# A change to a kernel

A Trainium2 kernel in Tile. Each change is traced through the code before it is run; then its result is given, and at the end why.

## The inputs

From the reference program:

~~~python
D_MODEL = 1024
BATCH = 1
SEQ = 256
DEPTH = 2
D_FF = 2816
NORM_EPS = 1e-6
FFN_RES_WEIGHT = 0.5
GM_WIDTH = 512
GM_GROUPS = 4
GM_CHUNK = 128
RET_HEADS = 4
RET_DK = 64
RET_DV = 128
RET_CHUNK = 128
NSA_HEADS = 8
NSA_KV = 2
NSA_REP = NSA_HEADS // NSA_KV
NSA_DH = 64
CMP_LEN = 32
CMP_STRIDE = 16
CMP_HIDDEN = 128
SLC_BLOCK = 64
N_SELECT = 16
WINDOW = 512
Q_BLOCK = 128
N_NSA_BRANCH = 3
N_MIXERS = 3
MIX_WIDTH = 512
IN_SPLITS = (GM_WIDTH, GM_WIDTH, RET_HEADS * RET_DK, RET_HEADS * RET_DK, RET_HEADS * RET_DV, RET_HEADS * RET_DV, NSA_HEADS * NSA_DH, 6 * NSA_KV * NSA_DH, N_NSA_BRANCH * NSA_HEADS)
D_IN = sum(IN_SPLITS)
BIG = 1e9
NEG = -1e30
kernel_name = 'hybrid_gmlp_retention_nsa_macaron'
_first_inputs = setup_inputs
_narrow_inputs = setup_inputs
~~~

The reference program's inputs, by name, type and shape:

~~~text
x: float32 [1, 256, 1024]
ffn1_norm: float32 [2, 1024]
ffn1_w1: float32 [2, 1024, 5632]
ffn1_w2: float32 [2, 2816, 1024]
mix_norm: float32 [2, 1024]
w_in: float32 [2, 1024, 3864]
gm_ln_g: float32 [2, 512]
gm_ln_b: float32 [2, 512]
gm_ws: float32 [2, 4, 128, 128]
gm_bs: float32 [2, 4, 128]
ret_gn_g: float32 [2, 512]
ret_gn_b: float32 [2, 512]
cmp_pos: float32 [2, 2, 32, 64]
cmp_w1: float32 [2, 2, 2048, 128]
cmp_w2: float32 [2, 2, 128, 64]
w_branch_out: float32 [2, 3, 512, 1024]
w_merge_gate: float32 [2, 1024, 3072]
b_merge_gate: float32 [2, 3072]
w_o: float32 [2, 1024, 1024]
ffn2_norm: float32 [2, 1024]
ffn2_w1: float32 [2, 1024, 5632]
ffn2_w2: float32 [2, 2816, 1024]
final_norm: float32 [1024]
~~~

## The kernel

This version passes the check below.

~~~python
from contextlib import ExitStack
import concourse.bass as bass
import concourse.tile as tile
from concourse import mybir
from concourse._compat import with_exitstack
F32 = mybir.dt.float32
F32R = mybir.dt.float32r
AF = mybir.ActivationFunctionType
ALU = mybir.AluOpType
AX = mybir.AxisListType
L = 2
D = 1024
T = 256
FF = 2816
NJ = FF // 128
EPS = 1e-6
NEG = -1e30
GC = 0.7978845608028654
GS = 0.21145921592590802
W2_SPLIT = (8, 8, 6)
SLOT = 1024
AHEAD = 2
FFN_SPLIT = 7
MIX_SPLIT = 5
HID = (2, 4, 5, 7)
WIDE = 7
W1_WIDE = 1
W1_WIDE_END = 22
WARM = 12
WAIT_NORM = 3.0
WAIT_POW = 1.0
WAIT_FIRST = 16.0
WAIT_FOLD = 3.0
WAIT_CMP = 7.0
WAIT_COPY = 0.5
WAIT_SCORE = 4.5
WAIT_PT = 3.5
WAIT_CB = 8.0
WAIT_GN = 3.5
WAIT_LN = 6.0
WAIT_GMLP = 10.0
def _pieces():
    w1 = [(8, 128)] * (2 * NJ)
    w2 = [(k, 128) for k in W2_SPLIT] * 8
    win = [(8, 128)] * 4 + [(3, 280), (3, 280), (2, 280)] + [(8, 128)] * 12 + [(4, 256)] * 8 + [(8, 128)] * 8
    merge = [(8, 128)] * (24 + 8 + 4)
    return (w1 + w2 + win + merge + [(8, 128)] * 8 + w1 + w2) * L
@with_exitstack
def tile_hybrid_block(
    ctx: ExitStack,
    tc: tile.TileContext,
    w: bass.AP,
    x: bass.AP,
    norms: bass.AP,
    gn: bass.AP,
    bmg: bass.AP,
    lnp: bass.AP,
    bs: bass.AP,
    wst: bass.AP,
    cw2: bass.AP,
    cpos: bass.AP,
    c_sq: bass.AP,
    c_alibi: bass.AP,
    c_decay: bass.AP,
    c_cmp: bass.AP,
    c_vm: bass.AP,
    out: bass.AP,
):
    nc = tc.nc
    PSUM = bass.MemoryType.PSUM
    const = ctx.enter_context(tc.tile_pool(name="const", bufs=1))
    ring = ctx.enter_context(tc.tile_pool(name="ring", bufs=1))
    act = ctx.enter_context(tc.tile_pool(name="act", bufs=1))
    ps = ctx.enter_context(tc.tile_pool(name="ps", bufs=1, space=PSUM))
    ctx.enter_context(tc.manual_schedule(engines={mybir.EngineType.PE}))
    uid = [0]
    def nm(s):
        uid[0] += 1
        return f"{s}_{uid[0]}"
    def ctile(shape, src, eng, name, bufs=1):
        t = const.tile(shape, F32, tag=name, name=nm(name), bufs=bufs)
        eng.dma_start(t, src)
        return t
    def s8(dt=F32R):
        return act.tile([128, 2, 4, 256], dt, tag="s8", name=nm("s8"), bufs=6)
    def flat8(dt=F32):
        t = s8(dt)
        return [t[:, i].rearrange("p a b -> p (a b)") for i in range(2)]
    def x16():
        return act.tile([128, 2, 8, 256], F32R, tag="xhl", name=nm("xhl"), bufs=2)
    def t2(tag="t2", bufs=6):
        return act.tile([128, 512], F32, tag=tag, name=nm(tag), bufs=bufs)
    def small(n, tag="small", bufs=22):
        return act.tile([128, n], F32, tag=tag, name=nm(tag), bufs=bufs)
    def pmm():
        return ps.tile([128, 512], F32, tag="mm", name=nm("mm"), bufs=2)
    def psc():
        return ps.tile([128, 512], F32, tag="sc", name=nm("sc"), bufs=3)
    def pso():
        return ps.tile([128, 512], F32, tag="o", name=nm("o"), bufs=1)
    def pms():
        return ps.tile([128, 512], F32, tag="ms", name=nm("ms"), bufs=2)
    V = nc.vector
    S = nc.scalar
    G = nc.gpsimd
    clk = [0.0]
    sides = []
    def mm(o, lhsT, rhs, start, stop):
        nc.tensor.matmul(o, lhsT=lhsT, rhs=rhs, start=start, stop=stop)
        n = 1
        for d in rhs.shape[1:]:
            n *= d
        if lhsT.dtype == F32R:
            clk[0] += max(n / 2400.0, 0.107) + 0.0025
        else:
            clk[0] += max(4 * n / 2400.0, 0.214)
    def transpose(o, i):
        nc.tensor.transpose(o, i, ident)
        clk[0] += 0.109
    class Side:
        def __init__(self, gen):
            self.gen, self.wake, self.done = gen, clk[0], False
        def ready(self):
            w_ = self.wake
            return w_() if callable(w_) else clk[0] >= w_
        def step(self):
            try:
                d = next(self.gen)
                self.wake = d if callable(d) else clk[0] + d
            except StopIteration:
                self.done = True
                sides.remove(self)
    def side(gen):
        sd = Side(gen)
        sd.kind = gen.__name__
        sides.append(sd)
        return sd
    def run_sides():
        for sd in list(sides):
            if not sd.done and sd.ready():
                sd.step()
    def finish(cond, *kinds):
        while not cond():
            n = 0
            for sd in list(sides):
                if cond():
                    return
                if not sd.done and (not kinds or sd.kind in kinds) and (not callable(sd.wake) or sd.wake()):
                    sd.step()
                    n += 1
            assert n
    woff = [0]
    specs = _pieces()
    pool_lo = [8]
    queue = []
    def issue(cuts=1, between=None):
        kn, n = specs[len(queue)]
        raw = ring.tile([128, SLOT], F32, tag="raw", name=nm("raw"), bufs=3)
        hl = ring.tile([128, 2, SLOT], F32R, tag="hl", name=nm("hl"), bufs=4)
        hi, lo = hl[:, 0], hl[:, 1]
        o, m = woff[0], kn * n
        woff[0] += 128 * m
        src = w[o:o + 128 * m].rearrange("(p f) -> p f", p=128)
        for c in range(cuts):
            if between:
                between(c)
            s_ = slice(c * m // cuts, (c + 1) * m // cuts)
            nc.sync.dma_start(raw[:, s_], src[:, s_])
            S.copy(hi[:, s_], raw[:, s_])
            cut = m if cuts > 1 else (kn * pool_lo[0] // 8) * n
            for e, a, b in ((V, s_.start, min(cut, s_.stop)), (G, max(cut, s_.start), s_.stop)):
                if a < b:
                    e.tensor_tensor(out=lo[:, a:b], in0=raw[:, a:b], in1=hi[:, a:b].bitcast(F32), op=ALU.subtract)
        w3 = hl[:, :, :m].rearrange("p c (k n) -> p c k n", n=n)
        queue.append([w3[:, :, k] for k in range(kn)])
    used = [0]
    def piece(kn, n, cuts=1, between=None, ahead=AHEAD):
        if between:
            issue(cuts, between)
        i = used[0]
        while len(queue) < len(specs) and len(queue) <= i + ahead:
            issue({1: 4, 2: 2}.get(len(queue), 1))
        used[0] += 1
        assert specs[i] == (kn, n)
        r, queue[i] = queue[i], None
        return r
    def mm_feat(o, wk, ak, first, last):
        n = len(wk)
        for i in range(n):
            wh, wl = wk[i][:, 0], wk[i][:, 1]
            ah, al = ak[i][:, 0], ak[i][:, 1]
            mm(o, lhsT=wh, rhs=ah, start=first and i == 0, stop=False)
            mm(o, lhsT=wh, rhs=al, start=False, stop=False)
            mm(o, lhsT=wl, rhs=ah, start=False, stop=last and i == n - 1)
            yield
    def mm_wide(o, wk, ak, first, last):
        n = len(wk)
        for i in range(n):
            mm(o.rearrange("p (a b) -> p a b", a=2), lhsT=wk[i][:, 0], rhs=ak[i], start=first and i == 0, stop=False)
            mm(o[:, 0:256], lhsT=wk[i][:, 1], rhs=ak[i][:, 0], start=False, stop=last and i == n - 1)
            yield
    def mm_pair(os_, wks, ak):
        n = len(ak)
        for i0, i1 in ((0, n - 2), (n - 2, n)):
            for o, wk in zip(os_, wks):
                yield from mm_feat(o, wk[i0:i1], ak[i0:i1], i0 == 0, i1 == n)
    def mm_tok(o, wk, ak, half, first, last):
        n = len(wk)
        t = slice(half * 128, half * 128 + 128)
        for i in range(n):
            wh, wl = wk[i][:, 0], wk[i][:, 1]
            ah, al = ak[i][:, 0], ak[i][:, 1]
            mm(o, lhsT=ah[:, t], rhs=wh, start=first and i == 0, stop=False)
            mm(o, lhsT=ah[:, t], rhs=wl, start=False, stop=False)
            mm(o, lhsT=al[:, t], rhs=wh, start=False, stop=last and i == n - 1)
            yield
    C = {}
    BF = mybir.dt.bfloat16
    g_norm = const.tile([128, 7, 8], F32, tag="gnorm", name="gnorm")
    nc.scalar.dma_start(g_norm, norms)
    xall = const.tile([128, 8, 256], F32, tag="x", name="x")
    xs = [xall[:, k] for k in range(8)]
    ones = const.tile([128, 128], F32, tag="ones", name="ones")
    G.memset(ones, 1.0)
    mhalf = const.tile([128, 4], F32, tag="mhalf", name="mhalf")
    G.memset(mhalf, -0.5)
    S.activation(mhalf[:, 2:4], mhalf[:, 0:2], AF.Copy)
    def warm(n):
        wp = pso()
        for i in range(n):
            nc.tensor.matmul(wp[:, 0:128], lhsT=ones, rhs=ones, start=True, stop=True)
    warm(WARM)
    def norm_begin(i):
        st = {"i": i, "n": 0, "q": []}
        if i < 6:
            hl = x16()
            st["h"], st["l"] = hl[:, 0], hl[:, 1]
            st["a"] = [hl[:, :, k] for k in range(8)]
        st["acc"] = act.tile([128, 256], F32, tag="acc", name=nm("acc"), bufs=1)
        return st
    def norm_tile(st, k, late=False):
        if st["i"] < 6:
            g = g_norm[:, st["i"], k:k + 1]
            S.activation(st["h"][:, k], xs[k], AF.Copy, scale=g)
            V.scalar_tensor_tensor(st["l"][:, k], xs[k], g, st["h"][:, k].bitcast(F32), op0=ALU.mult, op1=ALU.subtract)
        if late:
            return
        square(st, k)
    def square(st, k):
        last = st["n"] == 7 and st["i"] > 0
        if st["n"] == 0:
            G.tensor_tensor(out=st["acc"], in0=xs[k], in1=xs[k], op=ALU.mult)
        else:
            q = act.tile([128, 256], F32, tag="sq", name=nm("sq"), bufs=2)
            if last and st["i"] < 6:
                S.activation(q, xs[k], AF.Square)
            else:
                (V if last else G).tensor_tensor(out=q, in0=xs[k], in1=xs[k], op=ALU.mult)
            if last and st["i"] == 6:
                st["sq"] = q
            else:
                (V if last else G).tensor_tensor(out=st["acc"], in0=st["acc"], in1=q, op=ALU.add)
        st["n"] += 1
    def norm_col(st):
        p = pms()
        parts = [st["acc"]] + ([st["sq"]] if "sq" in st else [])
        for h in range(2):
            for n, t in enumerate(parts):
                mm(p[:, h:h + 1], lhsT=t[:, h * 128:h * 128 + 128], rhs=ones[:, 0:1], start=n == 0, stop=n == len(parts) - 1)
        c = small(2, "col", 2)
        V.tensor_scalar(c, p[:, 0:2], 1.0 / D, EPS, op0=ALU.mult, op1=ALU.add)
        r = small(2, "rcol", 2)
        G.tensor_tensor(out=r, in0=c, in1=mhalf[:, 0:2], op=ALU.pow)
        return r
    def norm_end(st, d0=WAIT_NORM, d1=WAIT_POW):
        yield d0
        r = norm_col(st)
        yield d1
        q = pms()
        for h in range(2):
            transpose(q[:, h * 128:h * 128 + 128], r[:, h:h + 1].to_broadcast([128, 128]))
        st["r"], st["R"] = r, q[:, 0:256]
        if st["i"] < 6:
            st["R"] = act.tile([128, 256], F32, tag="R", name=nm("R"), bufs=2)
            V.tensor_copy(st["R"], q[:, 0:256])
        for f in st["q"]:
            f()
    def when_scaled(st, f):
        if "R" in st:
            f()
        else:
            st["q"].append(f)
    def scaled(st):
        return lambda: "R" in st
    def x_update(d, p, nst):
        for i in range(0, p.shape[-1], 256):
            V.scalar_tensor_tensor(xs[d], p[:, i:i + 256], 0.5, xs[d], op0=ALU.mult, op1=ALU.add)
        norm_tile(nst, d)
    def ffn(st, nxt, first=False, load=None):
        hs = []
        t4 = []
        def evac(j, p):
            R2 = st["R"][:, None, :].to_broadcast([128, 2, 256])
            if j % 4 == 0:
                t4[:] = [s8()]
            h4, l4 = t4[0][:, 0], t4[0][:, 1]
            t, u = t2(), t2()
            t3 = t.rearrange("p (a b) -> p a b", a=2)
            if isinstance(p, list):
                for n in range(2):
                    S.copy(t3[:, n], p[n][:, 256:512])
                    V.tensor_tensor(out=t3[:, n], in0=p[n][:, 0:256], in1=t3[:, n], op=ALU.add)
                V.tensor_tensor(out=t3, in0=t3, in1=R2, op=ALU.mult)
            elif isinstance(p, tuple):
                for n in range(2):
                    V.tensor_tensor(out=t3[:, n], in0=p[n][:, 0:256], in1=st["R"], op=ALU.mult)
            else:
                V.tensor_tensor(out=t3, in0=p.rearrange("p (a b) -> p a b", a=2), in1=R2, op=ALU.mult)
            S.activation(u[:, 0:256], t[:, 0:256], AF.Silu)
            V.tensor_tensor(out=u[:, 256:512], in0=u[:, 0:256], in1=t[:, 256:512], op=ALU.mult)
            S.copy(h4[:, j % 4], u[:, 256:512])
            V.tensor_tensor(out=l4[:, j % 4], in0=u[:, 256:512], in1=h4[:, j % 4].bitcast(F32), op=ALU.subtract)
            hs.append(t4[0][:, :, j % 4])
        for j in range(NJ):
            if j == 4:
                pool_lo[0] = FFN_SPLIT
                if load is not None:
                    side(loads(load))
            wide = W1_WIDE <= j < W1_WIDE_END if not first else 4 <= j < W1_WIDE_END
            p = [pmm(), psc()] if wide else pmm() if j % 2 == 0 else psc()
            if wide:
                for half in range(2):
                    yield from mm_wide(p[half], piece(8, 128), st["a"], True, True)
                when_scaled(st, lambda j=j, p=p: evac(j, p))
                continue
            if j == 0 and not first:
                wks = [piece(8, 128), piece(8, 128)]
                p = (p, psc())
                yield from mm_pair([p[0][:, 0:256], p[1][:, 0:256]], wks, st["a"])
            for half in range(2):
                if j == 0 and not first:
                    break
                if first and j == 0 and half == 0:
                    def xload(c):
                        nc.sync.dma_start(xall[:, 2 * c:2 * c + 2], x[:, 2 * c:2 * c + 2])
                        for k in (2 * c, 2 * c + 1):
                            norm_tile(st, k, True)
                    wk = piece(8, 128, 4, xload)
                    for k in range(8):
                        square(st, k)
                else:
                    wk = piece(8, 128)
                yield from mm_feat(p[:, half * 256:half * 256 + 256], wk, st["a"], True, True)
            when_scaled(st, lambda j=j, p=p: evac(j, p))
        if len(hs) < NJ:
            finish(scaled(st))
        pool_lo[0] = 8
        nst = norm_begin(nxt)
        for d in range(8):
            p = pmm()
            f, o = (mm_wide, p) if d < WIDE else (mm_feat, p[:, 0:256])
            k = 0
            for n in W2_SPLIT:
                wk = piece(n, 128)
                yield from f(o, wk, hs[k:k + n], k == 0, k + n == NJ)
                k += n
            x_update(d, o, nst)
        side(norm_end(nst))
        return nst
    def gelu2(z, o, n):
        q = t2()[:, :n]
        S.activation(q, z, AF.Square, scale=GS)
        V.scalar_tensor_tensor(q, q, 1.0, z, op0=ALU.add, op1=ALU.mult)
        S.activation(q, q, AF.Tanh, scale=GC)
        V.scalar_tensor_tensor(o, q, 1.0, z, op0=ALU.add, op1=ALU.mult)
    P = {}
    def loads(l):
        yield 0.0
        if l == 0:
            C["alibi"] = const.tile([128, 8, 256], BF, tag="alibi", name="alibi")
            tmp = s8(F32)
            for i in range(2):
                nc.sync.dma_start(tmp[:, i], c_alibi[:, 4 * i:4 * i + 4])
                G.tensor_copy(C["alibi"][:, 4 * i:4 * i + 4], tmp[:, i])
            C["decay"] = ctile([128, 4, 256], c_decay, nc.sync, "decay")
            C["ccmp"] = ctile([128, 2, 2, 4, 2, 16], c_cmp, nc.sync, "ccmp")
            V.tensor_tensor(out=fold, in0=ident[:, 0:30], in1=ident[:, 30:60], op=ALU.add)
            C["vm"] = ctile([128, 8], c_vm, nc.sync, "vm")
        P["lng"] = ctile([128, 2, 512], lnp[l:l + 1].to_broadcast([128, 2, 512]), nc.sync, "lng")
        P["bsb"] = ctile([128, 4, 128], bs[l:l + 1].to_broadcast([128, 4, 128]), nc.sync, "bsb")
        P["wt"] = ctile([128, 4, 128], wst[:, l], nc.sync, "wt")
        for g in range(4):
            G.tensor_tensor(out=P["wt"][:, g], in0=P["wt"][:, g], in1=tri, op=ALU.mult)
        P["w2c"] = ctile([128, 192], cw2[:, l], nc.sync, "w2c")
        P["pos"] = ctile([128, 2, 16], cpos[:, l], nc.sync, "pos")
        P["gnc"] = ctile([128, 2, 4], gn[:, l], nc.sync, "gnc")
        P["bm"] = ctile([128, 24], bmg[:, l], nc.sync, "bm")
        V.tensor_scalar(P["bm"], P["bm"], 0.5, None, op0=ALU.mult)
    def mixer(l, st, nxt):
        a = st["a"]
        lng, bsb, wt, w2c, pos, gnc, bm = (P[k] for k in ("lng", "bsb", "wt", "w2c", "pos", "gnc", "bm"))
        alibi, decay, ccmp, vm = (C[k] for k in ("alibi", "decay", "ccmp", "vm"))
        Xs = [t[:, 0:960].rearrange("p (k c n) -> p k c n", c=2, n=30) for t in flat8(F32R)]
        QT = x16()
        QS = QT[:, 0].rearrange("p (g j) t -> p g j t", g=2)
        tb = s8(F32).rearrange("p i a b -> p (i a) b")
        QZa = tb[:, 0:4].rearrange("p (b v) t -> p b v t", b=2)
        QZ = [QZa[:, b] for b in range(2)]
        kTr = [tb[:, 4], tb[:, 5]]
        vr = [tb[:, 6:8].rearrange("p a b -> p (a b)"), t2("vr2", 1)]
        for z in QZ:
            G.memset(z[0:64, 1], 0.0)
            G.memset(z[64:128, 0], 0.0)
        dd, AT0 = flat8()
        AT1, sg = flat8()
        vls, gus = flat8()
        yns = dd.rearrange("p (i a) -> p i a", i=2)
        dd = dd.rearrange("p (i v t) -> p i v t", i=2, v=2)
        sg = sg.rearrange("p (h t) -> p h t", h=4)
        ATs = [AT0, AT1]
        VZ = [QT[:, 1, 4 * i:4 * i + 4].rearrange("p a b -> p (a b)").rearrange("p (k b c d) -> p k b c d", k=2, b=2, c=4) for i in range(2)]
        for z in VZ:
            G.memset(z.bitcast(F32)[:, :, :, 1:3], 0.0)
        KK = act.tile([128, 2, 2, 528], F32R, tag="ks", name=nm("ks"), bufs=1)
        G.memset(KK.bitcast(F32)[:, :, :, 0:16], 0.0)
        KS = [KK[:, 0], KK[:, 1]]
        HX = act.tile([128, 4, 2, 16], F32, tag="hx", name=nm("hx"), bufs=1)
        G.memset(HX, 0.0)
        VC = t2("vc", 1).rearrange("p (j c) -> p j c", j=4)
        yh, yl, yt, ms = {}, {}, {}, []
        ev = set()
        def new_y(b):
            yt[b] = s8()
            yh[b], yl[b] = yt[b][:, 0], yt[b][:, 1]
        new_y(1)
        def has(*names):
            return lambda: all(n in ev for n in names)
        def mirror(lo, hi):
            yield WAIT_COPY
            f = KK.bitcast(F32)
            nc.sync.dma_start(f[64:128, :, 0, lo:hi], f[0:64, :, 0, lo:hi])
            nc.sync.dma_start(f[0:64, :, 1, lo:hi], f[64:128, :, 1, lo:hi])
            ev.add(f"k{lo}")
        def split_k(src, lo, hi):
            for v in range(2):
                s_ = slice(v * 64, v * 64 + 64)
                S.copy(KS[0][s_, v, lo:hi], src(v)[s_])
                V.tensor_tensor(out=KS[1][s_, v, lo:hi], in0=src(v)[s_], in1=KS[0][s_, v, lo:hi].bitcast(F32), op=ALU.subtract)
            side(mirror(lo, hi))
        cT = t2()
        def compress():
            hid = []
            yield has("cT")
            c3 = cT.rearrange("p (i t) -> p i t", i=2)
            for v in range(2):
                nc.sync.dma_start(dd[0:64, :, v], c3[v * 64:v * 64 + 64])
                nc.sync.dma_start(dd[64:128, :, v, 0:255], c3[v * 64:v * 64 + 64, :, 1:256])
            for i in range(2):
                X = t2()[:, 0:480]
                X4 = X.rearrange("p (k v n) -> p k v n", k=16, v=2)
                for v in range(2):
                    for hf in range(2):
                        V.tensor_tensor(out=X4[:, 8 * hf:8 * hf + 8, v],
                                        in0=dd[:, i, v, 16 * hf:16 * hf + 240].rearrange("p (n s) -> p s n", s=16)[:, 0:16:2],
                                        in1=pos[:, i, 8 * hf:8 * hf + 8, None].to_broadcast([128, 8, 15]), op=ALU.add)
                Xk = X.rearrange("p (k n) -> p k n", n=30)
                S.copy(Xs[i][:, :, 0], Xk)
                V.tensor_tensor(out=Xs[i][:, :, 1], in0=Xk, in1=Xs[i][:, :, 0].bitcast(F32), op=ALU.subtract)
            for i in range(2):
                yield has(f"c1{i}")
                pc = t2()[:, 0:256]
                S.copy(pc[0:60], pcs[i][0:60, 0:256])
                yield WAIT_FOLD
                p = pms()
                for c in range(2):
                    mm(p[:, 0:30], lhsT=pc[0:60, c * 128:c * 128 + 128], rhs=fold[0:60], start=c == 0, stop=c == 1)
                h = small(64, "hid", 2)
                V.tensor_copy(h[:, 0:30], p[:, 0:30])
                gelu2(h[:, 0:30], h[:, 32:62], 30)
                hid.append(h[:, 32:62])
            for v in range(2):
                V.tensor_scalar(HX[:, :, v, 0:15], hid[1][:, None, v * 15:v * 15 + 15].to_broadcast([128, 4, 15]), 0.5, None, op0=ALU.mult)
            yield WAIT_CMP
            p = pms()
            mm(p[:, 0:30], lhsT=w2c[:, 0:128], rhs=hid[0], start=True, stop=True)
            kc = small(32, "hid", 2)
            V.tensor_scalar(kc[:, 0:30], p[:, 0:30], 0.5, None, op0=ALU.mult)
            split_k(lambda v: kc[:, v * 15:v * 15 + 15], 0, 15)
            p = pms()
            mm(p[:, 0:64], lhsT=HX.rearrange("p j g n -> p (j g n)"), rhs=w2c[:, 128:192], start=True, stop=True)
            V.tensor_tensor(out=VC.rearrange("p j (g d) -> p (j g) d", d=64), in0=p[:, None, 0:64].to_broadcast([128, 8, 64]),
                            in1=vm[:, :, None].to_broadcast([128, 8, 64]), op=ALU.mult)
            new_y(0)
            ev.add("cmp")
        pcs = []
        def hidden(n):
            i, hf = n // 2, n % 2
            if hf == 0:
                pcs.append(pms())
            wk = piece(8, 128)
            for k in range(8):
                mm(pcs[i][0:60, 0:256].rearrange("p (c n) -> p c n", c=2), lhsT=Xs[i][:, 8 * hf + k].rearrange("p c n -> p (c n)"), rhs=wk[k],
                   start=hf == 0 and k == 0, stop=hf == 1 and k == 7)
                yield
            if hf:
                ev.add(f"c1{i}")
        gate = []
        os, scs = {}, {}
        def unit(qt, g):
            qs = slice(qt * 128, qt * 128 + 128)
            nk = 128 * (qt + 1)
            if g == 0:
                scs[qt] = act.tile([128, 128], F32, tag="scc", name=nm("scc"), bufs=2)
            sc4 = scs[qt].rearrange("p (j g n) -> p j g n", j=4, g=2)
            Ps = []
            prev = {(0, 1): "t00", (1, 0): "t01", (1, 1): "t10"}.get((qt, g))
            for j in range(4):
                if j == 1 and prev:
                    yield has(prev)
                q_ = QS[:, g, j, qs]
                if qt == 0:
                    p = psc()
                    for i in range(2):
                        mm(p[:, 0:288].rearrange("p (b n) -> p b n", b=2), lhsT=q_, rhs=KS[i][:, g, 0:512].rearrange("p (b n) -> p b n", b=2)[:, :, 0:144],
                           start=i == 0, stop=i == 1)
                    sv = [p[:, 16:144], p[:, 160:288]]
                else:
                    p, p2 = psc(), psc()
                    for i in range(2):
                        mm(p[:, 0:272], lhsT=q_, rhs=KS[i][:, g, 0:272], start=i == 0, stop=i == 1)
                    for i in range(2):
                        mm(p2[:, 0:256], lhsT=q_, rhs=KS[i][:, g, 272:528], start=i == 0, stop=i == 1)
                    sv = [p[:, 16:272], p2[:, 0:256]]
                Pt = act.tile([128, 2, 256], F32, tag="P", name=nm("P"), bufs=5)
                mx = small(2)
                sm = small(2)
                for b in range(2):
                    V.tensor_tensor_reduce(out=Pt[:, b, 0:nk], in0=sv[b], in1=alibi[:, g * 4 + j, 256 - nk:256], scale=1.0,
                                           scalar=-3e38, op0=ALU.add, op1=ALU.max, accum_out=mx[:, b:b + 1])
                V.tensor_tensor(out=sc4[:, j, g], in0=p[:, 0:16], in1=ccmp[:, 0, qt, j, g], op=ALU.add)
                V.tensor_scalar(mx, mx, -1.0, None, op0=ALU.mult)
                for b in range(2):
                    S.activation(Pt[:, b, 0:nk], Pt[:, b, 0:nk], AF.Exp, bias=mx[:, b:b + 1], accum_out=sm[:, b:b + 1])
                cf = small(2)
                V.reciprocal(cf, sm)
                V.tensor_tensor(out=cf, in0=cf, in1=gate[qt][:, g * 4 + j, 1:3], op=ALU.mult)
                V.tensor_scalar(Pt[:, 0, 0:nk], Pt[:, 0, 0:nk], cf[:, 0:1], None, op0=ALU.mult)
                S.activation(Pt[:, 1, 0:nk], Pt[:, 1, 0:nk], AF.Copy, scale=cf[:, 1:2])
                Ps.append(Pt)
                yield WAIT_SCORE
            ev.add(f"s{qt}{g}")
            yield 2.5
            if g == 0:
                if qt == 1:
                    yield has("yc0")
                os[qt] = pso()
            o = os[qt]
            banks = [(b, kb) for b in range(2) for kb in range(qt + 1)]
            PT = {}
            def pv(n):
                b, kb = banks[n]
                ph, pl = PT.pop(n)
                vh, vl_ = (VZ[i][:, kb, b, 2 * g:2 * g + 2].rearrange("p c d -> p (c d)") for i in range(2))
                mm(o, lhsT=vh, rhs=ph, start=g == 0 and n == 0, stop=False)
                mm(o, lhsT=vl_, rhs=ph, start=False, stop=False)
                mm(o, lhsT=vh, rhs=pl, start=False, stop=False)
            for n, (b, kb) in enumerate(banks):
                pt = psc()
                for j in range(4):
                    transpose(pt[:, j * 128:j * 128 + 128], Ps[j][:, b, kb * 128:kb * 128 + 128])
                ph = act.tile([128, 512], F32R, tag="ph", name=nm("ph"), bufs=2)
                pl = act.tile([128, 512], F32R, tag="pl", name=nm("pl"), bufs=1)
                S.copy(ph, pt)
                V.tensor_tensor(out=pl, in0=pt, in1=ph.bitcast(F32), op=ALU.subtract)
                PT[n] = (ph, pl)
                if n == len(banks) - 1:
                    ev.add(f"t{qt}{g}")
                yield WAIT_PT
                pv(n)
            ev.add(f"u{qt}{g}")
        def cmp_branch(qt):
            yield has(f"s{qt}0", f"s{qt}1")
            sc = scs[qt]
            s3 = sc.rearrange("p (h n) -> p h n", n=16)
            mx = small(8)
            V.tensor_reduce(out=mx, in_=s3, axis=AX.X, op=ALU.max)
            V.tensor_tensor(out=s3, in0=s3, in1=mx[:, :, None].to_broadcast([128, 8, 16]), op=ALU.subtract)
            S.activation(sc, sc, AF.Exp)
            yield 2.0
            V.tensor_tensor(out=sc, in0=sc, in1=ccmp[:, 1, qt].rearrange("p j g n -> p (j g n)"), op=ALU.mult)
            sm = small(8)
            V.tensor_reduce(out=sm, in_=s3, axis=AX.X, op=ALU.add)
            V.tensor_scalar(sm, sm, 1e-30, None, op0=ALU.max)
            V.reciprocal(sm, sm)
            V.tensor_tensor(out=sm.rearrange("p (j g) -> p g j", g=2), in0=sm.rearrange("p (j g) -> p g j", g=2),
                            in1=gate[qt][:, :, 0].rearrange("p (g j) -> p g j", g=2), op=ALU.mult)
            V.tensor_tensor(out=s3, in0=s3, in1=sm[:, :, None].to_broadcast([128, 8, 16]), op=ALU.mult)
            yield WAIT_CB
            p = pms()
            transpose(p[:, 0:128], sc)
            ct = act.tile([128, 128], F32, tag="sct", name=nm("sct"), bufs=1)
            S.copy(ct, p[:, 0:128])
            yield 3.0
            yield has(f"u{qt}0", f"u{qt}1", "yalloc")
            o = os[qt]
            for j in range(4):
                mm(o[:, j * 128:j * 128 + 128], lhsT=VC[:, j], rhs=ct, start=False, stop=j == 3)
            qs = slice(qt * 128, qt * 128 + 128)
            o3 = o.rearrange("p (j t) -> p j t", j=4)
            S.copy(yh[2][:, :, qs], o3)
            V.tensor_tensor(out=yl[2][:, :, qs], in0=o3, in1=yh[2][:, :, qs].bitcast(F32), op=ALU.subtract)
            ev.add(f"yc{qt}")
        def attention():
            yield has("cmp", "q", "k0", "k16", "v")
            yield 4.0
            for qt in range(2):
                for g in range(2):
                    side(unit(qt, g))
                    yield has(f"s{qt}{g}")
                side(cmp_branch(qt))
        def retention():
            yield has("qr", "kr")
            yield 2.0
            AT = []
            for b in range(2):
                for jb in range(2):
                    ni = 256 - 128 * jb
                    p = pms()
                    p3 = p[:, 0:2 * ni].rearrange("p (h i) -> p h i", h=2)
                    mm(p3, lhsT=kTr[b][:, jb * 128:jb * 128 + 128], rhs=QZ[b][:, :, jb * 128:256], start=True, stop=True)
                    A3 = ATs[b][:, 512 * jb:512 * jb + 2 * ni].rearrange("p (h i) -> p h i", h=2)
                    V.tensor_tensor(out=A3, in0=p3, in1=decay[:, 2 * b:2 * b + 2, 0:ni], op=ALU.mult)
                    AT.append(A3)
                    yield 2.5
            yield has("vr", "cmp")
            yield 1.5
            for it in range(2):
                o = pms()
                for h in range(4):
                    for jb in range(it + 1):
                        mm(o[:, h * 128:h * 128 + 128], lhsT=AT[2 * (h // 2) + jb][:, h % 2, (it - jb) * 128:(it - jb) * 128 + 128],
                           rhs=vr[jb][:, h * 128:h * 128 + 128], start=jb == 0, stop=jb == it)
                stt = small(24, "bn", 2)
                mv = small(8)
                mv3 = mv.rearrange("p (h c) -> p h c", c=2)
                for h in range(4):
                    V.bn_stats(stt[:, h * 6:h * 6 + 6], o[:, h * 128:h * 128 + 128])
                    V.bn_aggr(mv3[:, h], stt[:, h * 6:h * 6 + 6])
                rs = small(8)
                V.tensor_scalar(rs[:, 0:4], mv3[:, :, 1], EPS, None, op0=ALU.add)
                G.tensor_tensor(out=rs[:, 4:8], in0=rs[:, 0:4], in1=mhalf, op=ALU.pow)
                yn = yns[:, it]
                yield WAIT_GN
                for h in range(4):
                    V.tensor_scalar(yn[:, h * 128:h * 128 + 128], o[:, h * 128:h * 128 + 128], mv3[:, h, 0:1], rs[:, 4 + h:5 + h],
                                    op0=ALU.subtract, op1=ALU.mult)
            yield 7.0
            yield has("sg")
            yield 2.0
            for it in range(2):
                yn = yns[:, it]
                p = pms()
                y = t2()
                ts_ = slice(it * 128, it * 128 + 128)
                for h in range(4):
                    hs = slice(h * 128, h * 128 + 128)
                    transpose(p[:, hs], yn[:, hs])
                for h in range(4):
                    hs = slice(h * 128, h * 128 + 128)
                    S.activation(y[:, hs], p[:, hs], AF.Identity, scale=gnc[:, 0, h:h + 1], bias=gnc[:, 1, h:h + 1])
                y3 = y.rearrange("p (h t) -> p h t", h=4)
                V.tensor_tensor(out=y3, in0=y3, in1=sg[:, :, ts_], op=ALU.mult)
                S.activation(yh[1][:, :, ts_], y3, AF.Copy, scale=0.5)
                V.scalar_tensor_tensor(yl[1][:, :, ts_], y3, 0.5, yh[1][:, :, ts_].bitcast(F32), op0=ALU.mult, op1=ALU.subtract)
            mt = s8(F32)
            ms.extend([mt[:, 0], mt[:, 1]])
            new_y(2)
            ev.update(("yb", "yalloc"))
        u2 = {}
        vl = []
        def gv_evac(c):
            def f(p):
                for h in range(2):
                    S.activation(vls[:, 512 * h + c * 256:512 * h + c * 256 + 256], p[:, h * 256:h * 256 + 256], AF.Copy, scale=st["r"][:, h:h + 1])
                if c:
                    side(gv_norm())
            return f
        def gv_norm():
            yield 0.0
            v2 = [vls[:, 512 * h:512 * h + 512] for h in range(2)]
            for h in range(2):
                gelu2(v2[h], v2[h], 512)
            yield 3.0
            mvs, rss = [], []
            for h in range(2):
                stt = small(6, "bn", 2)
                mv = small(2)
                V.bn_stats(stt, v2[h])
                V.bn_aggr(mv, stt)
                rs = small(2)
                V.tensor_scalar(rs[:, 0:1], mv[:, 1:2], 4 * EPS, None, op0=ALU.add)
                G.tensor_tensor(out=rs[:, 1:2], in0=rs[:, 0:1], in1=mhalf[:, 0:1], op=ALU.pow)
                mvs.append(mv)
                rss.append(rs)
            yield WAIT_LN
            for h in range(2):
                V.tensor_scalar(v2[h], v2[h], mvs[h][:, 0:1], rss[h][:, 1:2], op0=ALU.subtract, op1=ALU.mult)
                G.tensor_tensor(out=v2[h], in0=v2[h], in1=lng[:, 0], op=ALU.mult)
                G.tensor_tensor(out=v2[h], in0=v2[h], in1=lng[:, 1], op=ALU.add)
                vl.append(v2[h])
            ev.add("gv")
        def gmlp(g, z):
            yield lambda: 0 in yh and "gv" in ev
            yield WAIT_GMLP
            q = pms()
            for n in range(2):
                mm(q[:, n * 128:n * 128 + 128], lhsT=vl[n][:, g * 128:g * 128 + 128], rhs=wt[:, g], start=True, stop=True)
            y = t2()
            V.tensor_tensor(out=y[:, 0:256].rearrange("p (n t) -> p n t", n=2), in0=q[:, 0:256].rearrange("p (n t) -> p n t", n=2),
                            in1=bsb[:, g:g + 1].to_broadcast([128, 2, 128]), op=ALU.add)
            V.scalar_tensor_tensor(y[:, 256:512], y[:, 0:256], 0.5, z, op0=ALU.mult, op1=ALU.mult)
            S.copy(yh[0][:, g], y[:, 256:512])
            V.tensor_tensor(out=yl[0][:, g], in0=y[:, 256:512], in1=yh[0][:, g].bitcast(F32), op=ALU.subtract)
            ev.add(f"ya{g}")
        side(compress())
        side(attention())
        side(retention())
        def feat(n, f, pair=False, after=None):
            for j in range(0, n, 2):
                p = pmm()
                if pair:
                    p = (p[:, 0:256], psc()[:, 0:256])
                    wks = [piece(8, 128), piece(8, 128)]
                    yield from mm_pair(p, wks, a)
                    when_scaled(st, lambda p=p: f(0, p))
                    return
                else:
                    for i in range(2):
                        wk = piece(8, 128)
                        yield from mm_feat(p[:, i * 256:i * 256 + 256], wk, a, True, True)
                        if after is not None and after + j + i in HID:
                            yield from hidden(HID.index(after + j + i))
                when_scaled(st, lambda j=j, p=p: f(j, p.rearrange("p (a b) -> p a b", a=2)))
        def R2():
            return st["R"][:, None, :].to_broadcast([128, 2, 256])
        def tok(cuts, n, f):
            if n > 256:
                ps_ = [psc(), pmm()]
                k = 0
                for m in cuts:
                    wk = piece(m, n)
                    for i in range(m):
                        for h in range(2):
                            yield from mm_tok(ps_[h][:, 0:n], wk[i:i + 1], a[k:k + 1], h, k == 0, k == 7)
                        k += 1
                for h in range(2):
                    when_scaled(st, lambda h=h: f(h, ps_[h]))
            else:
                wk = []
                for i, m in enumerate(cuts):
                    wk += piece(m, n, ahead=min(AHEAD, 3 - i))
                p = pmm()
                for h in range(2):
                    yield from mm_tok(p[:, h * n:h * n + n], wk, a, h, True, True)
                when_scaled(st, lambda: f(p))
        def f_c(i, o):
            for n in range(2):
                V.tensor_tensor(out=cT[:, n * 256:n * 256 + 256], in0=o[n], in1=st["R"], op=ALU.mult)
            ev.add("cT")
        def f_qr(j, o):
            for v in range(2):
                s_ = slice(v * 64, v * 64 + 64)
                V.tensor_tensor(out=QZa[s_, :, v], in0=o[s_], in1=R2()[s_], op=ALU.mult)
            ev.add("qr")
        def f_k(j, o):
            kf = t2()
            V.tensor_tensor(out=kf.rearrange("p (a b) -> p a b", a=2), in0=o, in1=R2(), op=ALU.mult)
            split_k(lambda v: kf, 16, 528)
        def f_v(h, p):
            t = t2()
            S.activation(t[:, 0:280], p[:, 0:280], AF.Copy, scale=st["r"][:, h:h + 1])
            t4 = t[:, 0:256].rearrange("p (b c d) -> p b c d", b=2, c=2)
            for b in range(2):
                S.copy(VZ[0][:, h, b, 0:4:3], t4[:, b])
                V.tensor_tensor(out=VZ[1][:, h, b, 0:4:3], in0=t4[:, b], in1=VZ[0][:, h, b, 0:4:3].bitcast(F32), op=ALU.subtract)
            gt = small(24, "gate", 2)
            S.activation(gt, t[:, 256:280], AF.Tanh, scale=0.5)
            V.tensor_scalar(gt, gt, 0.5, 0.5, op0=ALU.mult, op1=ALU.add)
            gate.append(gt.rearrange("p (h b) -> p h b", b=3))
            if h:
                ev.add("v")
        def f_q(j, o):
            qf = t2()
            q3 = qf.rearrange("p (a b) -> p a b", a=2)
            V.scalar_tensor_tensor(q3, o, 0.125, R2(), op0=ALU.mult, op1=ALU.mult)
            ql = act.tile([128, 2, 256], F32R, tag="ql", name=nm("ql"), bufs=1)
            for v in range(2):
                s_ = slice(v * 64, v * 64 + 64)
                S.copy(QS[s_, v, j:j + 2], q3[s_])
                V.tensor_tensor(out=ql[s_], in0=q3[s_], in1=QS[s_, v, j:j + 2].bitcast(F32), op=ALU.subtract)
            f = QS.bitcast(F32)
            nc.sync.dma_start(f[64:128, 0, j:j + 2], ql.bitcast(F32)[0:64])
            nc.sync.dma_start(f[0:64, 1, j:j + 2], ql.bitcast(F32)[64:128])
            if j == 2:
                ev.add("q")
        def f_kr(b, o):
            V.tensor_tensor(out=tb[:, 4:6], in0=o, in1=R2(), op=ALU.mult)
            ev.add("kr")
        def f_vr(c):
            def f(p):
                for h in range(2):
                    S.activation(vr[h][:, c * 256:c * 256 + 256], p[:, h * 256:h * 256 + 256], AF.Copy, scale=st["r"][:, h:h + 1])
                if c:
                    ev.add("vr")
            return f
        def f_g(j, o):
            z, t = t2(), t2()
            V.tensor_tensor(out=z.rearrange("p (a b) -> p a b", a=2), in0=o, in1=R2(), op=ALU.mult)
            S.activation(t, z, AF.Tanh, scale=0.5)
            V.scalar_tensor_tensor(sg[:, j:j + 2].rearrange("p a b -> p (a b)"), t, 1.0, z, op0=ALU.add, op1=ALU.mult)
            if j == 2:
                ev.add("sg")
        def f_u(g, o):
            z = t2()
            V.tensor_tensor(out=z.rearrange("p (a b) -> p a b", a=2), in0=o, in1=R2(), op=ALU.mult)
            gu = gus[:, 256 * g:256 * g + 512]
            gelu2(z, gu, 512)
            side(gmlp(g, gu[:, 0:256]))
            side(gmlp(g + 1, gu[:, 256:512]))
        yield from feat(2, f_c, True)
        yield from feat(2, f_k)
        yield from tok((3, 3, 2), 280, f_v)
        pool_lo[0] = MIX_SPLIT
        yield from feat(4, f_q, after=0)
        yield from feat(2, f_qr, after=4)
        yield from feat(2, f_kr, after=6)
        for c in range(2):
            yield from tok((4, 4), 256, gv_evac(c))
        for c in range(2):
            yield from tok((4, 4), 256, f_vr(c))
        yield from feat(4, f_u)
        yield from feat(4, f_g)
        def gates(idx):
            p = pmm()
            for n, i in enumerate(idx):
                wk = piece(8, 128)
                yield from mm_feat(p[:, n * 256:n * 256 + 256], wk, a, True, True)
            t = t2("tg", 2)
            V.tensor_tensor(out=t.rearrange("p (a b) -> p a b", a=2), in0=p.rearrange("p (a b) -> p a b", a=2), in1=R2(), op=ALU.mult)
            for n, i in enumerate(idx):
                h = t[:, n * 256:n * 256 + 256]
                S.activation(h, h, AF.Tanh, scale=0.5, bias=bm[:, i:i + 1])
            return t
        def outs(pairs, wks, alloc=pmm):
            p = alloc()
            for n, (b, d) in enumerate(pairs):
                yield from mm_feat(p[:, n * 256:n * 256 + 256], wks[n], [yt[b][:, :, k] for k in range(4)], True, True)
            return p
        mv_ = []
        t_prev = yield from gates((0, 8))
        for d in range(8):
            if d < 7:
                t_next = yield from gates((d + 1, d + 9))
            if d == 0:
                finish(has("ya0", "ya1", "ya2", "ya3", "yb"), "retention", "gmlp", "gv_norm")
                mv_.extend(m.rearrange("p a b -> p (a b)") for m in ms)
            wk = piece(8, 128)
            p = yield from outs(((0, d), (1, d)), (wk[0:4], wk[4:8]))
            u = t2()
            V.scalar_tensor_tensor(u, t_prev, 1.0, p, op0=ALU.add, op1=ALU.mult)
            G.tensor_tensor(out=ms[d // 4][:, d % 4], in0=u[:, 0:256], in1=u[:, 256:512], op=ALU.add)
            t_prev = t_next
        t_prev = yield from gates((16, 17))
        mx_ = {}
        def split_mix(d, n):
            src = mv_[d // 4][:, d % 4 * 256:(d % 4 + n) * 256]
            h = mx_["h"][:, d:d + n].rearrange("p a b -> p (a b)")
            S.copy(h, src)
            V.tensor_tensor(out=mx_["l"][:, d:d + n].rearrange("p a b -> p (a b)"), in0=src, in1=h.bitcast(F32), op=ALU.subtract)
        for d in range(0, 8, 2):
            if d < 6:
                t_next = yield from gates((d + 18, d + 19))
            if d == 4:
                mx_["t"] = x16()
                mx_["h"], mx_["l"] = mx_["t"][:, 0], mx_["t"][:, 1]
                split_mix(0, 2)
                split_mix(2, 2)
            if d == 0:
                finish(has("yc0", "yc1"))
            wk = piece(8, 128)
            if d < 6:
                p = yield from outs(((2, d), (2, d + 1)), (wk[0:4], wk[4:8]), psc)
                dst = mv_[d // 4][:, d % 4 * 256:d % 4 * 256 + 512]
                u = t2()
                V.scalar_tensor_tensor(u, t_prev, 1.0, p, op0=ALU.add, op1=ALU.mult)
                G.tensor_tensor(out=dst, in0=dst, in1=u, op=ALU.add)
                if d == 4:
                    split_mix(4, 2)
            else:
                u = t2()
                for n in range(2):
                    p = yield from outs(((2, d + n),), (wk[4 * n:4 * n + 4],), psc)
                    h = u[:, n * 256:n * 256 + 256]
                    V.scalar_tensor_tensor(h, t_prev[:, n * 256:n * 256 + 256], 1.0, p[:, 0:256], op0=ALU.add, op1=ALU.mult)
                    dst = ms[1][:, 2 + n]
                    V.tensor_tensor(out=dst, in0=dst, in1=h, op=ALU.add)
                    split_mix(d + n, 1)
            t_prev = t_next
        nst = norm_begin(nxt)
        mk = [mx_["t"][:, :, k] for k in range(8)]
        p = (pmm()[:, 0:256], psc()[:, 0:256])
        yield from mm_pair(p, [piece(8, 128), piece(8, 128)], mk)
        for d in range(2):
            x_update(d, p[d], nst)
        for d in range(2, 8):
            p = pmm()
            f, o = (mm_wide, p) if d < WIDE else (mm_feat, p[:, 0:256])
            yield from f(o, piece(8, 128), mk, True, True)
            x_update(d, o, nst)
        side(norm_end(nst))
        return nst
    def drive(gen):
        while True:
            try:
                next(gen)
            except StopIteration as e:
                return e.value
            run_sides()
    def first_norm(st):
        yield 0.0
        nc.sync.dma_start(sq3, c_sq)
        yield from norm_end(st, WAIT_FIRST, 2.5)
    st = norm_begin(0)
    sq3 = const.tile([128, 2, 128], F32, tag="sq3", name="sq3")
    ident, tri = sq3[:, 0, :], sq3[:, 1, :]
    fold = const.tile([128, 30], F32, tag="fold", name="fold")
    side(first_norm(st))
    for l in range(L):
        st = drive(ffn(st, 3 * l + 1, l == 0, l))
        st = drive(mixer(l, st, 3 * l + 2))
        pool_lo[0] = 8
        st = drive(ffn(st, 3 * l + 3))
    finish(scaled(st))
    for k, n in ((0, 1), (1, 2), (3, 2), (5, 2), (7, 1)):
        t = t2()[:, 0:n * 256].rearrange("p (a b) -> p a b", b=256)
        for i in range(n):
            S.activation(t[:, i], xs[k + i], AF.Copy, scale=g_norm[:, 6, k + i:k + i + 1])
        V.tensor_tensor(out=t, in0=t, in1=st["R"][:, None, :].to_broadcast([128, n, 256]), op=ALU.mult)
        nc.sync.dma_start(out[:, k:k + n], t)
def _lay_out(inp):
    import numpy as np
    f = np.float32
    a = {k: np.ascontiguousarray(v) for k, v in inp.items()}
    parts = []
    def put(m, kn):
        n = m.shape[1]
        for k in range(0, m.shape[0], kn * 128):
            b = m[k:k + kn * 128].reshape(-1, 128, n)
            parts.append(b.transpose(1, 0, 2).reshape(-1))
    def put_w2(m):
        for d in range(8):
            k = 0
            for n in W2_SPLIT:
                put(m[k * 128:(k + n) * 128, d * 128:(d + 1) * 128], n)
                k += n
    def put_w1(m):
        for j in range(NJ):
            put(m[:, j * 128:(j + 1) * 128], 8)
            put(m[:, FF + j * 128:FF + (j + 1) * 128], 8)
    for l in range(L):
        put_w1(a["ffn1_w1"][l])
        put_w2(a["ffn1_w2"][l])
        wi = a["w_in"][l]
        kv = wi[:, 3072:3840].reshape(D, 6, 128)
        for c in (0, 1, 2, 4):
            put(kv[:, c], 8)
        put(np.concatenate([kv[:, 3], kv[:, 5], wi[:, 3840:3864]], axis=1), 3)
        c1 = a["cmp_w1"][l].reshape(4, 1024, 128)
        q = wi[:, 2560:3072].reshape(D, 2, 4, 64)
        for j in range(8):
            put(q[:, :, j].reshape(D, 128) if j < 4 else wi[:, 512 + j * 128:640 + j * 128], 8)
            if j in HID:
                put(c1[HID.index(j)], 8)
        for c in range(2):
            put(wi[:, 512 + c * 256:768 + c * 256], 4)
        for c in range(2):
            put(wi[:, 1536 + c * 256:1792 + c * 256], 4)
        for c in range(4):
            put(wi[:, c * 128:c * 128 + 128], 8)
        for c in range(4):
            put(wi[:, 2048 + c * 128:2176 + c * 128], 8)
        bo = a["w_branch_out"][l]
        bo_ab = bo[0:2].reshape(1024, D)
        bo_c = bo[2].reshape(2, 4, 64, D).transpose(1, 0, 2, 3).reshape(512, D)
        def put_gate(c):
            put(a["w_merge_gate"][l][:, c * 128:c * 128 + 128], 8)
        put_gate(0)
        put_gate(8)
        for d in range(8):
            if d < 7:
                put_gate(d + 1)
                put_gate(d + 9)
            put(bo_ab[:, d * 128:d * 128 + 128], 8)
        put_gate(16)
        put_gate(17)
        for d in range(0, 8, 2):
            if d < 6:
                put_gate(d + 18)
                put_gate(d + 19)
            put(np.concatenate([bo_c[:, d * 128:d * 128 + 128], bo_c[:, d * 128 + 128:d * 128 + 256]], axis=0), 8)
        for d in range(8):
            put(a["w_o"][l][:, d * 128:d * 128 + 128], 8)
        put_w1(a["ffn2_w1"][l])
        put_w2(a["ffn2_w2"][l])
    o = {}
    o["w"] = np.concatenate(parts)
    o["x"] = a["x"][0].T.reshape(8, 128, T).transpose(1, 0, 2)
    nr = [a[n][l] for l in range(L) for n in ("ffn1_norm", "mix_norm", "ffn2_norm")] + [a["final_norm"]]
    o["norms"] = np.stack(nr).reshape(7, 8, 128).transpose(2, 0, 1)
    o["gn"] = np.stack([a["ret_gn_g"], a["ret_gn_b"]], axis=1).reshape(L, 2, 4, 128).transpose(3, 0, 1, 2)
    o["bmg"] = a["b_merge_gate"].reshape(L, 24, 128).transpose(2, 0, 1)
    o["lnp"] = np.stack([a["gm_ln_g"], a["gm_ln_b"]], axis=1)
    o["bs"] = a["gm_bs"]
    o["wst"] = a["gm_ws"].transpose(3, 0, 1, 2)
    c2 = a["cmp_w2"]
    o["cw2"] = np.concatenate([c2[:, 0], c2[:, 0], c2[:, 1]], axis=2).transpose(1, 0, 2)
    o["cpos"] = a["cmp_pos"].reshape(L, 2, 16, 128).transpose(3, 0, 1, 2)
    p = np.arange(128)
    sq = np.zeros((128, 2, 128), f)
    sq[:, 0] = np.eye(128)
    sq[:, 1] = p[None, :] >= p[:, None]
    o["c_sq"] = sq
    slope = (2.0 ** -(np.arange(8) + 1.0)).reshape(2, 4)
    dist = (128 + p[:, None] - np.arange(256)[None, :]).astype(np.float64)
    al = np.zeros((128, 8, 256), f)
    for j in range(4):
        for g in range(2):
            al[:, g * 4 + j] = np.where(dist >= 0, -slope[g, j] * dist, NEG)
    o["c_alibi"] = al
    gam = np.log((1.0 - 2.0 ** (-5.0 - np.arange(4, dtype=f))).astype(f)).astype(np.float64)
    df = (np.arange(256)[None, :] - p[:, None]).astype(np.float64)
    o["c_decay"] = np.stack([np.where(df >= 0, np.exp(gam[h] * np.maximum(df, 0)) * 0.125, 0.0) for h in range(4)], axis=1).astype(f)
    cm = np.zeros((128, 2, 2, 4, 2, 16), f)
    for qt in range(2):
        dc = (qt * 128 + p[:, None] - (np.arange(16) * 16 + 31)[None, :]).astype(np.float64)
        ok = (dc >= 0) & (np.arange(16) < 15)[None, :]
        for j in range(4):
            for g in range(2):
                cm[:, 0, qt, j, g] = np.where(ok, -slope[g, j] * dc, NEG)
                cm[:, 1, qt, j, g] = ok
    o["c_cmp"] = cm
    jj, gg = p // 32, p // 16 % 2
    o["c_vm"] = (np.arange(8)[None, :] == (jj * 2 + gg)[:, None]).astype(f)
    return {k: np.ascontiguousarray(v) for k, v in o.items()}
_ORDER = ["w", "x", "norms", "gn", "bmg", "lnp", "bs", "wst", "cw2", "cpos", "c_sq", "c_alibi", "c_decay", "c_cmp", "c_vm"]
def kernel(**inputs):
    import numpy as np
    import concourse.bacc as bacc
    from concourse.bass_utils import run_bass_kernel_spmd
    laid = _lay_out(inputs)
    nc = bacc.Bacc("TRN2", target_bir_lowering=False, num_devices=1)
    arrays, args = {}, []
    for name in _ORDER:
        v = laid[name]
        arrays[f"in_{name}_dram"] = v
        args.append(nc.dram_tensor(f"in_{name}_dram", v.shape, mybir.dt.from_np(v.dtype), kind="ExternalInput").ap())
    args.append(nc.dram_tensor("out_0_dram", (128, 8, T), F32, kind="ExternalOutput").ap())
    with tile.TileContext(nc) as tc:
        tile_hybrid_block(tc, *args)
    r = run_bass_kernel_spmd(nc, [arrays], core_ids=[0])
    got = np.asarray(r.results[0]["out_0_dram"])
    return np.ascontiguousarray(got.transpose(1, 0, 2).reshape(D, T).T)[None]
~~~

## The check

Each version is built for the chip and then run in the instruction-level simulator with its race detector on. The run must end, and the outputs must be finite and agree with the reference within bounds. A version can fail by a data race, a semaphore race, a deadlock, NaN or inf, wrong values, a read of memory that it has not written, or a refusal by the build. The simulator fills memory that was never written with NaN and refuses most reads of bytes that still belong to an earlier tile. Tile gives a tile its slot at its first write; tiles of one tag take their slots in the order in which the code first writes them, while other ready work may be reordered; a deadlock over slots is found when the kernel is built.

## Change 1, to the kernel above

~~~diff
--- before.py
+++ after.py
@@ -26,10 +26,10 @@
 WIDE = 7
 W1_WIDE = 1
 W1_WIDE_END = 22
-WARM = 12
+WARM = 11
 WAIT_NORM = 3.0
 WAIT_POW = 1.0
-WAIT_FIRST = 16.0
+WAIT_FIRST = 16.5
 WAIT_FOLD = 3.0
 WAIT_CMP = 7.0
 WAIT_COPY = 0.5
@@ -73,6 +73,7 @@
     act = ctx.enter_context(tc.tile_pool(name="act", bufs=1))
     ps = ctx.enter_context(tc.tile_pool(name="ps", bufs=1, space=PSUM))
     ctx.enter_context(tc.manual_schedule(engines={mybir.EngineType.PE}))
+    const.tile([128, 24], F32, tag="align", name="align")
     uid = [0]
     def nm(s):
         uid[0] += 1
@@ -90,7 +91,7 @@
         return act.tile([128, 2, 8, 256], F32R, tag="xhl", name=nm("xhl"), bufs=2)
     def t2(tag="t2", bufs=6):
         return act.tile([128, 512], F32, tag=tag, name=nm(tag), bufs=bufs)
-    def small(n, tag="small", bufs=22):
+    def small(n, tag="small", bufs=19):
         return act.tile([128, n], F32, tag=tag, name=nm(tag), bufs=bufs)
     def pmm():
         return ps.tile([128, 512], F32, tag="mm", name=nm("mm"), bufs=2)
@@ -193,6 +194,14 @@
             mm(o, lhsT=wh, rhs=al, start=False, stop=False)
             mm(o, lhsT=wl, rhs=ah, start=False, stop=last and i == n - 1)
             yield
+    def mm_chunks(o, wk, ak):
+        for c in range(4):
+            for j, (cw, ca) in enumerate(((0, 0), (0, 1), (1, 0))):
+                for k in (2 * c, 2 * c + 1):
+                    mm(o, lhsT=wk[k][:, cw], rhs=ak[k][:, ca], start=k == 0 and j == 0, stop=k == 7 and j == 2)
+            yield
+    def gate_pool(t):
+        G.tensor_copy(small(1), t.bitcast(F32)[:, 0:1])
     def mm_wide(o, wk, ak, first, last):
         n = len(wk)
         for i in range(n):
@@ -346,10 +355,12 @@
                         for k in (2 * c, 2 * c + 1):
                             norm_tile(st, k, True)
                     wk = piece(8, 128, 4, xload)
+                    gate_pool(queue[2][7][:, 1])
                     for k in range(8):
                         square(st, k)
-                else:
-                    wk = piece(8, 128)
+                    yield from mm_chunks(p[:, 0:256], wk, st["a"])
+                    continue
+                wk = piece(8, 128)
                 yield from mm_feat(p[:, half * 256:half * 256 + 256], wk, st["a"], True, True)
             when_scaled(st, lambda j=j, p=p: evac(j, p))
         if len(hs) < NJ:
~~~

### Trace

1. Hunks in order.
- `WARM` goes from 12 to 11: one matmul fewer into the `o` bank.
- `WAIT_FIRST` goes from 16.0 to 16.5: this moves the emission point of the first `norm_col` and of the transposes after it.
- `const.tile([128, 24], F32, tag="align")`: a new tag in the SBUF pool `const`, 96 bytes per partition, never named again.
- `small` goes from 22 to 19 slots.
- `mm_chunks` is a new PE order for one piece. `gate_pool` is a new Pool copy from a weight tile into a `small(1)` tile.
- In `ffn`, for `first and j == 0 and half == 0`: the gate comes before the squares, `mm_chunks` replaces `mm_feat`, and then comes `continue`. All other halves that reach this place take `wk = piece(8, 128)` and `mm_feat`.

2. `WARM`. The loop writes `wp[:, 0:128]` with start and stop both true on each trip, and nobody reads it. The count does not enter `clk`, since `warm` calls `nc.tensor.matmul` directly. Eleven trips change no value. Closed.

3. Space. The widest `small` tile under the default tag is `small(8)`, 32 bytes. Three slots fewer give back 96 bytes and `align` takes 24 × 4 = 96 bytes, so the sum is level if no slot is rounded up. The tile has no reader, so no unwritten byte is read through it. How the builder handles a tile with no accessor is not in the printed lines.

4. Do 19 `small` slots starve? Tiles that live past a yield are the ones that matter.
- In `unit`, `mx`, `sm` and `cf` (three per j) are all consumed before `yield WAIT_SCORE`, and of the tiles made per j only `Pt` lives on.
- `cmp_branch` consumes `mx` before its 2.0 yield and `sm` before `WAIT_CB`.
- `retention` holds `mv` and `rs` for 3.5; `gv_norm` holds two pairs for 6.0.

In 6.0 units of `clk`, two unit steps give 6 tiles; with 4 from `gv_norm`, 4 from `retention` and 2 or 4 from `cmp_branch`, that is 16 to 18. Should the count ever reach 19, the waiting first write needs one of the held tiles released. Its readers in `gv_norm` are V operations on `v2` and `rs[:, 1:2]`, which depend on V and Pool results already emitted. In `retention` they need `o`, whose matmuls are already emitted. Neither needs a later PE instruction, and only PE is manually scheduled. No cycle forms.

5. `mm_chunks`, by hand.
- c=0: j=0 multiplies wh·ah for k=0 (start true) and k=1; j=1 is wh·al for k=0,1; j=2 is wl·ah for k=0,1.
- c=1 takes k=2,3 and c=2 takes k=4,5, all with start false.
- c=3 takes k=6,7, and stop is true only at k=7, j=2.

That is 24 products, the same set as in `mm_feat`, with a single start. The first write clears the bank's bits. The later ones find k=0's columns set and add. All of them cover `p[:, 0:256]`, so the sum is right apart from rounding order.

6. Does the second half harm the first? Half 1 starts a group on `p[:, 256:512]` of the same bank. The Trainium skill's PSUM page says a first matmul clears bits over the whole bank but leaves the data, and that only a still open group is damaged. Half 0 issued its last product earlier on PE, where matmuls complete in program order. Closed.

7. Control flow in `ffn`. At half 0 `continue` goes to half 1, where `wk = piece(8, 128)` takes index 1 and `mm_feat` runs. Then `when_scaled` registers `evac(0, p)` once. For `not first`, `if j == 0 and not first: break` still precedes everything. The piece order is unchanged, so the assertion on `specs` holds.

8. Does `queue[2]` exist at the gate? In `piece(8, 128, 4, xload)`, `issue(4, xload)` brings the length to 1. With i = 0 and ahead = 2 the loop issues while the length is at most 2: length 1 with 4 cuts, length 2 with 2 cuts, ending at 3. Only `queue[0]` is set to None. `queue[2][7]` is `w3[:, :, 7]`, shape [128, 2, 128]; `[:, 1]` is the lo half, and `[:, 0:1]` after the F32 bitcast is one word at offset 896 of lo.

9. Who writes that word? Piece 2 has cuts=2, so `cut = m` = 1024 and V writes 512:1024 of lo in the second trip. The Pool copy therefore reads written bytes, after that V subtract through Tile's tracking. The operands are SBUF float32 on both sides, legal for Pool. The `small(1)` result has no reader, and its slot's next writer is ordered by Tile.

10. Can the gate deadlock? Pool then waits for piece 2's DMA, its S copy and its V subtract. Those need `raw` slot 3 of 3 and `hl` slot 3 of 4, both free at the start; the x work in `norm_tile(..., True)`, emitted ahead of them, uses S and V only. `pool_lo` is 8, so Pool has no share of the early lo work. Nothing on the path awaits a square. Closed.

11. The dangerous place: `pmm` has two slots, held by j=0 and j=2 until `evac`, and `evac` needs `st["R"]`, made by PE transposes. PE keeps code order. If j=4's matmul (third `pmm`) preceded those transposes, PE would hang. So the clock is computed: a 256-column F32R product costs 0.107 + 0.0025 = 0.1095, and three make a unit of 0.3285. j=0..3 are 8 pieces of 8 units, 64 units.

12. `mm_chunks` yields every 2 units. The first yield is at 0.657: the side runs to `yield 0.0`. The second is at 1.314: the `sq3` DMA, then wake = 1.314 + 16.5 = 17.814. With the old code it was 0.657 + 16.0 = 16.657.

13. The first later yield at or above 17.814 is unit 55 (18.0675). `norm_col` adds two fp32 products, 2 × 0.214 = 0.428, so `clk` is 18.4955 and wake is 20.9955. Seven more units give 20.795, too early; eight give 21.1235, at unit 63. The transposes and `st["R"]` are emitted there, and the queued `evac` of j=0, 1, 2 follow. That is one unit before the end of j=3, so ahead of j=4's first matmul. `evac(3)` then runs directly. The margin is thin but the arithmetic is fixed, since no other side exists until `loads` at j=4.

14. Are the inputs of that `norm_col` emitted earlier? All eight `square` calls precede the first yield, and `ident` is loaded by the DMA at the second yield, before the transposes. On PE, `norm_col` waits for `acc`. The `pow` on Pool follows.

15. Weighing. No value changes beyond summation order, no new access is unordered, and the slot cuts leave no cycle. The riskiest new access is Pool's read of `queue[2][7][:, 1]`, closed by the V subtract in `issue`. The riskiest timing is `WAIT_FIRST`, closed by unit 63 of 64. The residue is the tile without accessors. The forecast is a pass.

Verdict before the run: it passes the check (chance of passing: 88 in 100).

### Result

The version passed the check.

## Why change 1 passed

A near version deadlocked:

~~~text
DeadlockException: Deadlock detected!
Tile ks_1255_9011 (needed by I-9012, InstMemset from kernel.py::436) is waiting for a slot of tag 'ks' of pool 'act' (bufs=1); all of that tag's slots are held by ks_282_2080.
Tile hx_1256_9013 (needed by I-9014, InstMemset from kernel.py::439) is waiting for a slot of tag 'hx' of pool 'act' (bufs=1); all of that tag's slots are held by hx_283_2082.
Tile mm_39_413 (needed by I-421, InstMatmult from kernel.py::110) is waiting for a slot of tag 'mm' of pool 'ps' (bufs=2); all of that tag's slots are held by mm_26_288, mm_4_94.
[cut]
~~~

From that version to this one:

~~~diff
--- before.py
+++ after.py
@@ -30,5 +30,5 @@
 WAIT_NORM = 3.0
 WAIT_POW = 1.0
-WAIT_FIRST = 18.0
+WAIT_FIRST = 16.5
 WAIT_FOLD = 3.0
 WAIT_CMP = 7.0
~~~

The weak point is the first norm, which emits its transposes by the kernel's own clock. PE keeps code order, and `pmm` has two slots, taken by j=0 and j=2. Both stay held until `evac` reads `st["R"]`, which those transposes produce; j=4's `p = [pmm(), psc()]` needs a third. So the transposes must be emitted before j=4's first matmul. This rule comes from the code and the stated slot rule.

With `WAIT_FIRST = 16.5`, wake is 1.314 + 16.5 = 17.814. `norm_col` comes after unit 55 (18.0675) and raises the clock to 18.4955; adding 2.5 gives 20.9955. Unit 63 (21.1235) emits the transposes, one unit before j=3 ends at unit 64.

With 18.0, the only line that differs, wake is 19.314. `norm_col` follows unit 59 and raises the clock to 19.8095, so the next wake is 22.3095. Unit 64 stands at 21.452, so three `mm_wide` units of j=4 are issued first. The message says so: `mm_39_413`, needed by I-421, waits while `mm_26_288` and `mm_4_94` hold both slots; likely j=4 against j=2 and j=0. The `ks` and `hx` lines follow from the stall, likely. The build finds this, so there is no program.

On a chip. No chip run of this version is shown, and a pass in the simulator leaves that open.

The trace in hindsight. The forecast was right. Steps 11 to 13 decided it, and their numbers recount: 0.1095 per product, 0.3285 per unit, 64 units, wakes 17.814 and 20.9955, transposes at unit 63. 

Step 4's count of 16 to 18 live `small` tiles is an estimate over timing. Its conclusion rests on V and Pool being free to reorder, and the pass agrees that 19 slots suffice. Step 3 left open how the builder treats the unwritten `align` tile; the pass shows that it builds. The gate's Pool read and the reordered products also ran with no fault reported in the simulator.

To carry over. When a delay constant or the yield spacing changes in a kernel that emits hand-ordered PE work by a modelled clock, recompute the unit at which the releasing transposes are emitted, and compare it with the first matmul that needs another PSUM slot.
